# A change to a kernel

A Trainium2 kernel in raw Bass. Each change is traced through the code before it is run; then its result is given, and at the end why.

## The inputs

From the reference program:

~~~python
D_MODEL = 1024
BATCH = 1
SEQ = 256
DEPTH = 2
CTX_LEN = 256
GRID_W = 64
CONV_DIM = 512
CONV_K = 31
NA_HEADS = 8
HEAD_DIM = 64
NA_DIM = NA_HEADS * HEAD_DIM
NA_KH_MAX = 8
NA_KW = 16
ROPE_THETA = 10000.0
FFN_DIM = 2816
FFN_CONV_K = 3
N_BRANCH = 2
EPS = 1e-6
GLU_END = 2 * CONV_DIM
QKV_END = GLU_END + 3 * NA_DIM
IN_DIM = QKV_END + N_BRANCH * D_MODEL
N_MIXERS = 2
SB_HEADS = 16
SB_HEAD_DIM = D_MODEL // SB_HEADS
Q_BLOCK = 128
D_RNN = (D_MODEL * 5) // 4
LRU_BLOCKS = 10
LRU_BLOCK_W = D_RNN // LRU_BLOCKS
CONV_W = 4
LRU_C = 8.0
D_FF = ((8 * D_MODEL // 3 + 127) // 128) * 128
N_SUB = 3
MACARON_W = 0.5
N_SB_LAYERS = (DEPTH + 1) // 2
N_LRU_LAYERS = DEPTH // 2
_drawn_inputs = setup_inputs
def setup_inputs(seed=0):
    out = dict(first_inputs(seed))
    for name, value in second_inputs(seed + 1).items():
        if name != "x":
            out[name + "_2"] = value
    return out
def setup_inputs(seed=0):
    import zlib
    import numpy as np
    out = dict(_drawn_inputs(seed))
    spreads = {}
    factors = {'norm1_g': 8.0,
     'conv_dw_b': 6.096,
     'conv_ln_g': 8.0,
     'conv_ln_b': 8.0,
     'na_rpb': 8.0,
     'norm2_g': 5.443,
     'ffn_dw_b': 4.849,
     'lru_b_r_2': 7.524,
     'lru_b_i_2': 3.331,
     'final_norm_g_2': 2.803}
    for name, (base, spread) in spreads.items():
        noise = np.random.default_rng([zlib.crc32(name.encode()), seed]).standard_normal(out[name].shape)
        drawn = base * np.exp(spread * noise) if base else spread * noise
        out[name] = jnp.asarray(drawn.astype(out[name].dtype))
    for name, factor in factors.items():
        out[name] = (out[name] * factor).astype(out[name].dtype)
    return out
~~~

## The kernel

This version passes the check below. Parts that the changes do not touch are left out, as marked.

~~~python
from contextlib import ExitStack
from dataclasses import dataclass
import numpy as np
import concourse.bass as bass
from concourse import mybir
P = 128
D = 1024
T = 256
DC = D // P
GRID_W = 64
CONV_C, CONV_K = 4, 31
PAD = CONV_K // 2
UW = T + 2 * PAD + 2
HD = 64
NA_H, NA_C = 8, 4
SB_H = 16
FC = 22
FA = 12
RC = 10
LRU_SLAB = (3, 2)
LRU_PARTS = (range(0, 6), range(6, RC))
SLAB = 16 * P
# ... lines 23 to 26 left out
HALF = SLAB // 2
EPS = 1e-6
N_MOD_A, N_MOD_B = 6 * D // 256, 9 * D // 256
N_MOD = 2 * N_MOD_A + 2 * N_MOD_B
N_FIRST = 8
N_DOUBLE = N_MOD_A + 9
# ... lines 33 to 40 left out
def param_columns():
    at, n = {}, 0
# ... lines 43 to 50 left out
        at[name] = (n, k)
        n += k
    return at, n
PCOL, NPARAM = param_columns()
TCOL = {"ident": (0, 128), "ones": (128, 128), "ntri": (256, 128), "nones": (384, 128), "cos": (512, 256),
# ... lines 56 to 75 left out
def build(nc, a):
    plan = []
    def stage(kind, src, width, bodies, **kw):
        src = src if isinstance(src, tuple) else (src, src)
        width = width if isinstance(width, tuple) else (width, width)
        plan.append(("slabs", Stage(kind, src, width, bodies, **kw)))
# ... lines 82 to 97 stand in the diff
        norm(x, "a", l, 3, l * N_MOD_A + 20)
        stage("upa", a[f"w_up{l}"], SLAB, FC // 2, mods=l, arg=dict(l=l))
        for part in range(2):
            stage("down", a[f"w_down{l}{part}"], (FA, FC - FA)[part] * P, 4, kc=(FA, FC - FA)[part], mods=int(early),
                  arg=dict(x=x, kind="a", l=l, v=5, need=(l + 1) * N_MOD_A, part=part))
    def ffn_b(l, f, sub, mods=1):
# ... lines 104 to 136 left out
    of_kind, seen, before, n_h, n_bias, had_x = {}, {}, None, 0, 0, False
# ... lines 138 to 184 left out
    first = next(s for what, s in plan if what == "slabs")
    with ExitStack() as ctx:
        def sb(name, shape, dt=F32):
            return ctx.enter_context(nc.sbuf_tensor(name, shape, dt))
        def sem(name):
            return ctx.enter_context(nc.semaphore(name))
# ... lines 191 to 193 left out
        res = {"x": sb("x_res", [P, DC, T]), "ctx": sb("ctx_res", [P, DC, T])}
        h_hi = sb("h_hi", [P, DC, T], F32R)
        h_lo = sb("h_lo", [P, DC, T], F32R)
        e_at = -(-nc.sbuf_base // 32) * 32
        e_both = sb("e_both", [P, 2, FC, T], F32R)
        e_hi, e_lo = e_both[:, 0], e_both[:, 1]
# ... lines 200 to 205 stand in the diff
        cols = sb("cols", [P, 4, 8])
        small = sb("small", [P, 8, RC])
        arena = sb("arena", [P, 11392])
        bias = sb("bias", [P, 2, 2, 256])
        idle = sb("idle", [P, T], F32R)
# ... lines 211 to 219 left out
        dst = {"q": view(0, NA_C, T), "k": view(1024, NA_C, T), "kc": view(3072, NA_C, T),
# ... lines 221 to 233 left out
        nsq = view(0, DC, T)
# ... lines 235 to 237 left out
        l_i, l_t = e_plain[:, 0, RC:2 * RC, :], e_plain[:, 1, RC:2 * RC, :]
        assert free0 + 4096 <= 11392 and 3 * RC * T <= 11392 and 6144 + 2304 <= 11392
# ... lines 240 to 248 stand in the diff
            return par[:, at:at + n]
        def pview(name, k):
            at, n = PCOL[name]
            return par[:, at:at + n].rearrange("p (c k) -> p c k", k=k)
        def table(name):
            at, n = TCOL[name]
            return tab[:, at:at + n]
        raw_in = [[sem(f"raw_in{p}{f}") for f in range(2)] for p in range(2)]
        hi_ready, lo_ready = sem("hi_ready"), sem("lo_ready")
        half_done = sem("half_done")
# ... lines 259 to 265 stand in the diff
        updated = sem("updated")
        sq_ready, sq_added, sum_ready, log_ready, std_ready = (
            sem(k) for k in ("sq_ready", "sq_added", "sum_ready", "log_ready", "std_ready"))
        norm_ready, hn_hi, hn_lo = sem("norm_ready"), sem("hn_hi"), sem("hn_lo")
        norm_out = sem("norm_out")
        glu_sig, glu_mul = sem("glu_sig"), sem("glu_mul")
        q_copied, r_copied, q_roped, v_copied = (sem(k) for k in ("q_copied", "r_copied", "q_roped", "v_copied"))
        conv_tap = sem("conv_tap")
        ln_sum, ln_centred, ln_sq, ln_var, ln_ms, ln_std = (sem(f"ln_{k}") for k in
                                                            ("sum", "centred", "sq", "var", "ms", "std"))
        ln_scaled, ln_hi, ln_lo = sem("ln_scaled"), sem("ln_hi"), sem("ln_lo")
        bias_in = [sem("bias_in0"), sem("bias_in1")]
        att_s, att_max, att_exp, att_diag = sem("att_s"), sem("att_max"), sem("att_exp"), sem("att_diag")
        att_t, att_tc, att_o, att_hi, att_lo = (sem(f"att_{k}") for k in ("t", "tc", "o", "hi", "lo"))
        gate_copied = sem("gate_copied")
        gm_sig, gm_mul, gm_sum, gm_hi, gm_lo = (sem(f"gm_{k}") for k in ("sig", "mul", "sum", "hi", "lo"))
        up_lin, up_tap, up_silu, up_mul, up_hi, up_lo = (sem(f"up_{k}") for k in
                                                         ("lin", "tap", "silu", "mul", "hi", "lo"))
        upb_silu, upb_mul, upb_hi, upb_lo = (sem(f"upb_{k}") for k in ("silu", "mul", "hi", "lo"))
        st_z, st_ln, st_sp, st_r, st_v, st_w, st_o, st_hi, st_lo = (
            sem(f"st_{k}") for k in ("z", "ln", "sp", "r", "v", "w", "o", "hi", "lo"))
        lin_lin, lin_tap, lin_hi, lin_lo = (sem(f"lin_{k}") for k in ("lin", "tap", "hi", "lo"))
        lru_gates, lru_exp, lru_sq, lru_root, lru_y, lru_hi, lru_lo = (
            sem(f"lru_{k}") for k in ("gates", "exp", "sq", "root", "y", "hi", "lo"))
        stored, idle_set = sem("stored"), sem("idle_set")
# ... lines 291 to 316 left out
        def gate_chunks(b, p):
            at = sum(LRU_SLAB) * b + sum(LRU_SLAB[:p])
            return range(at, at + LRU_SLAB[p])
        def gate_sum(p, f, k):
            tile = (pb[0], ps_t)[f] if p == 0 else pb[1]
            return tile[:, k // 2 if p == 0 else f, T * (k % 2):T * (k % 2 + 1)]
        def wait_up(eng, s, value):
            if not isinstance(value, int) or value > 0:
# ... lines 325 to 331 stand in the diff
                    sp.dma_start(cact[:, 0, :], a["vectors"][:, 0:D]).then_inc(vec_in[0], 16)
                if k == 1:
                    sp.dma_start(res["ctx"][:], a["ctx"]).then_inc(setup_in[2], 16)
                if k == 3:
                    sp.dma_start(tab[:], a["tables"]).then_inc(setup_in[1], 16)
                    sp.dma_start(par[:], a["params"]).then_inc(setup_in[0], 16)
            def load(s, b, p):
                g, w = s.g0 + 2 * b + p, s.width[p] // 2
                j = b if s.kind == "lgate" else 2 * b + p
                for f in range(2):
                    wait_up(sp, lo_ready, 2 * g - 3 + f)
# ... lines 343 to 349 stand in the diff
            load(first, 0, 1)
            for what, s in plan:
                if what == "norm" and s["kind"] == "fa":
                    sp.wait_ge(att_max, NA_H * n_attn)
                    sp.dma_start(masks, a["masks"]).then_inc(masks_in, 16)
                if what != "slabs":
                    continue
                def body(b, is_first, last, s=s):
                    for p in range(2):
                        if not (s is first and is_first):
                            load(s, b, p)
                sweep(sp, s, body)
            for f in range(2):
                sp.wait_ge(norm_out, DC + 4 * (f + 1))
                sp.dma_start(a["y"][:, 4 * f:4 * f + 4, :], nsq[:, 4 * f:4 * f + 4, :]).then_inc(stored, 16)
# ... lines 365 to 385 stand in the diff
            def link(ins):
                chain[0] += 1
                ins.then_inc(act_chain, 1)
                act.wait_ge(act_chain, chain[0])
            def split_hi(nx, f):
                if nx is None:
                    return
                s, b, p = nx
                g, w = s.g0 + 2 * b + p, s.width[p] // 2
                act.wait_ge(raw_in[p][f], 16 * (s.g0 // 2) + 16 + 16 * b)
# ... lines 396 to 410 stand in the diff
                    act.wait_ge(eps_set, 1)
                    act.wait_ge(setup_in[2], 16)
                if n["first_x"]:
                    act.wait_ge(setup_in[3], 16)
                if not n["fused"]:
# ... lines 416 to 421 stand in the diff
                    act.wait_ge(vec_in[2], 16)
                    nc.scalar.activation(cact[:, 1, :], cact[:, 1, :], ACT.Silu).then_inc(c_ready, 1)
                if not n["fused"]:
                    act.preload_act_table_set("natural_log_exp_and_others")
                act.wait_ge(sum_ready, i + 1)
                nc.scalar.activation(nrm[:, 2, :], ps_t[:, 0, 0:T], ACT.Ln, bias=small[:, 0, 0:1], scale=1.0 / D)\
# ... lines 428 to 433 stand in the diff
                        nc.scalar.activation(h_hi[:, k, :], nsq[:, k, :], ACT.Identity, bias=cols[:, 1, k:k + 1])\
                            .then_inc(hn_hi, 1)
                if n["before"] is not None:
                    split_hi(late(n), 0)
            def do_glu(s):
# ... lines 439 to 444 stand in the diff
                        nc.scalar.activation(scr[:, p, 0, :], pb[p][:, 1, 0:T], ACT.Sigmoid).then_inc(glu_sig, 1)
                sweep(act, s, body)
            def do_q(s):
                r = s.arg
                def body(b, is_first, last):
# ... lines 450 to 455 stand in the diff
                            wait_up(act, q_roped, e - 1)
                            o = scr[:, p, :, :]
                        else:
                            o = dst[r["dst"]][:, j:j + 2, :]
                        nc.scalar.activation(o, pb[p][:, :, 0:T], ACT.Copy, scale=r["scale"])\
                            .then_inc(r_copied if r["rope"] else q_copied, 1)
                sweep(act, s, body)
            def do_v(s):
                def body(b, is_first, last):
# ... lines 465 to 470 stand in the diff
                            .then_inc(v_copied, 1)
# ... lines 472 to 474 left out
            def do_gate(s):
# ... lines 476 to 483 left out
                for h in range(NA_H + 2):
                    if h < NA_H:
# ... lines 486 to 488 left out
                        for t in range(2):
                            ins = nc.scalar.activation(att_p[:, h % 2, t, 0:keys], att_p[:, h % 2, t, 0:keys], ACT.Exp,
                                                       bias=small[:, 4 + h % 2, t:t + 1],
                                                       accum_out=small[:, 6 + h % 2, t:t + 1])
                        ins.then_inc(att_exp, 1)
                    if 1 <= h <= NA_H:
# ... lines 495 to 499 left out
                        nc.scalar.activation(
                            att_pt[:, k % 2, 0:nk, :].rearrange("p k (t q) -> p t k q", t=2),
                            ps_t[:, :, 0:keys].rearrange("p t (k q) -> p t k q", q=P), ACT.Copy).then_inc(att_tc, 1)
                        act.wait_ge(half_done, 2 * (s.g0 + j) + 2)
                        nc.scalar.activation(gates[:, :, j, :], pb[j % 2][:, 0, :].rearrange("p (c t) -> p c t", c=2),
                                             ACT.Copy).then_inc(gate_copied, 1)
                    if h >= 2:
# ... lines 507 to 509 left out
                        nc.scalar.activation(e_hi[r:r + HD, CONV_C + k // 2, :], ps_o[r:r + HD, k % 2, 0:T],
                                             ACT.Copy).then_inc(att_hi, 1)
# ... lines 512 to 516 left out
                    if h == LN_AT + 1:
                        act.wait_ge(ln_ms, i + 1)
                        link(nc.scalar.activation(ln_r[:, 2, :], ln_r[:, 0, :], ACT.Ln))
                        nc.scalar.activation(ln_r[:, 1, :], ln_r[:, 2, :], ACT.Exp, scale=-0.5).then_inc(ln_std, 1)
                for k in range(CONV_C):
                    act.wait_ge(ln_scaled, CONV_C * i + k + 1)
                    link(nc.scalar.activation(ln_y[:, k, :], cy[:, k, :], ACT.Silu, bias=pcol(f"ln_b{l}", k),
                                              scale=pcol(f"ln_g{l}", k)))
                    nc.scalar.activation(e_hi[:, k, :], ln_y[:, k, :], ACT.Copy).then_inc(ln_hi, 1)
                for f in range(4):
                    nc.scalar.activation(gates[:, :, 2 * f:2 * f + 2, :], gates[:, :, 2 * f:2 * f + 2, :],
                                         ACT.Sigmoid).then_inc(gm_sig, 1)
# ... lines 529 to 534 stand in the diff
                            act.wait_ge(gm_sum, 2 * s.e0 + k + 1)
                            nc.scalar.activation(e_hi[:, 8 + k, :], scr2[:, 0, f, :], ACT.Copy).then_inc(gm_hi, 1)
                sweep(act, s, body)
            def do_residual(s):
                x = res[s.arg["x"]]
                n = 2 if s.kind == "out" else 1
                def squares(j):
                    for q in range(n):
                        k = n * j + q
                        act.wait_ge(updated, s.x0 + k + 1)
# ... lines 545 to 550 stand in the diff
                            split_hi(following(s, b, p, last), 1)
                            squares(2 * b + p)
                        else:
                            prepare(split_hi, s, b, p, last)
# ... lines 555 to 558 left out
            def do_upa(s):
                l = s.arg["l"]
                taps, fb = pview(f"ffn_w{l}", 3), pview(f"ffn_b{l}", 1)
                def step(b, p, last, has_tail):
# ... lines 563 to 565 left out
                    if has_tail:
                        act.wait_ge(up_tap, 4 * e)
                        nc.scalar.activation(scr[:, 1 - p, 1, :], scr[:, 1 - p, 1, :], ACT.Silu).then_inc(up_silu, 1)
# ... lines 569 to 572 left out
                    nc.scalar.activation(scr[:, p, 1, :], pb[p][:, 1, 0:T], ACT.Identity,
                                         bias=fb[:, FC + j, :], scale=taps[:, FC + j, 1:2]).then_inc(up_lin, 1)
                    if has_tail:
                        act.wait_ge(up_mul, e)
                        nc.scalar.activation(e_hi[:, j - 1, :], scr[:, 1 - p, 0, :], ACT.Copy).then_inc(up_hi, 1)
# ... lines 578 to 669 left out
            def do_lru(n):
                early = LRU_PARTS[0].stop + 1
# ... lines 672 to 686 left out
        def _(dve):
            chain = [0]
            def link(ins):
                chain[0] += 1
                ins.then_inc(dve_chain, 1)
                dve.wait_ge(dve_chain, chain[0])
            def split_lo(nx, f):
                if nx is None:
                    return
                s, b, p = nx
                g, w = s.g0 + 2 * b + p, s.width[p] // 2
                at = slice(HALF * f, HALF * f + w)
# ... lines 699 to 720 stand in the diff
                if s.mods == 1:
# ... lines 722 to 742 stand in the diff
            link(nc.vector.reciprocal(u_, v_))
            link(nc.vector.tensor_tensor(u_, u_, e_, ALU.mult))
# ... lines 745 to 751 left out
            link(nc.vector.tensor_tensor(p_, p_, u_, ALU.add))
            link(nc.vector.tensor_scalar(small[:, 2, :], p_, 8.0, None, ALU.mult))
            link(nc.vector.tensor_scalar(small[:, 3, :], p_, -8.0, None, ALU.mult))
            nc.vector.memset(small[:, 0, :], EPS).then_inc(eps_set, 1)
            for g, f in ((0, 0), (0, 1), (1, 0)):
                split_lo((first, 0, g), f)
            def mod_vector(r, v, out, plus):
                if r["kind"] == "a":
# ... lines 760 to 766 stand in the diff
            def newton_rsqrt(ms, rough, t, r):
                link(nc.vector.tensor_tensor(t, ms, rough, ALU.mult))
                link(nc.vector.scalar_tensor_tensor(out=t, in0=t, scalar=-0.5, in1=rough, op0=ALU.mult, op1=ALU.mult))
                link(nc.vector.scalar_tensor_tensor(out=r, in0=t, scalar=1.5, in1=rough, op0=ALU.add, op1=ALU.mult))
            def norm_columns(n):
                kind, l, v = n["kind"], n["l"], n["v"]
                if kind in ("a", "b"):
                    wait_up(dve, hn_hi, DC * n["ih"])
                    mod_vector(n, v, 1, 0.0)
                    mod_vector(n, v + 1, 0, 1.0)
                    gain = {("a", 0): pcol(f"norm1{l}", 0, 8), ("a", 3): pcol(f"norm2{l}", 0, 8)}[(kind, v)] \
                        if kind == "a" else pcol(f"norm_b{l}", 8 * (v // 3), 8)
# ... lines 779 to 785 stand in the diff
                wait_up(dve, updated, n["x0"])
                link(nc.vector.scalar_tensor_tensor(out=t, in0=total, scalar=D * EPS, in1=rough, op0=ALU.add,
                                                    op1=ALU.mult))
# ... lines 789 to 794 stand in the diff
                        nc.vector.scalar_tensor_tensor(out=o, in0=x[:, k, :], scalar=pcol(f"final_{kind[1]}", k),
                                                       in1=nrm[:, 3, :], op0=ALU.mult, op1=ALU.mult)\
                            .then_inc(norm_out, 1)
                    if n["before"] is not None:
                        split_lo(late(n), 0)
                    return
                for k in range(DC):
# ... lines 802 to 804 left out
                for k in range(DC):
                    dve.wait_ge(hn_hi, DC * n["ih"] + k + 1)
                    nc.vector.scalar_tensor_tensor(out=h_lo[:, k, :], in0=nsq[:, k, :], scalar=cols[:, 1, k:k + 1],
                                                   in1=h_hi[:, k, :].bitcast(F32), op0=ALU.add,
                                                   op1=ALU.subtract).then_inc(hn_lo, 1)
                if n["before"] is not None:
                    split_lo(late(n), 0)
            def do_glu(s):
                pad_edges()
                def body(b, is_first, last):
                    for p in range(2):
                        j = 2 * b + p
                        prepare(split_lo, s, b, p, last)
# ... lines 818 to 823 left out
            def conv_piece(l, k0, i):
# ... lines 825 to 829 left out
                for n in range(n0, n1):
                    t, j = n // CONV_C, n % CONV_C
                    o, u = cy[:, j, :], u_pad[:, j, t:t + T]
                    if t == 0:
                        ins = nc.vector.tensor_scalar(o, u, w[:, j, 0:1], pcol(f"conv_b{l}", j), ALU.mult, ALU.add)
                    else:
                        dve.wait_ge(conv_tap, base + n - CONV_C + 1)
                        ins = nc.vector.scalar_tensor_tensor(out=o, in0=u, scalar=w[:, j, t:t + 1], in1=o,
# ... lines 838 to 868 left out
            def do_gate(s):
# ... lines 870 to 872 left out
                for h in range(NA_H + 2):
                    if h < NA_H:
                        dve.wait_ge(att_s, a0 + h + 1)
                        wait_up(dve, att_t, a0 + h - 1)
                        for t in range(2):
# ... lines 878 to 882 left out
                            ins = nc.vector.tensor_copy(att_p[:, h % 2, t, keys - 256:keys],
# ... lines 884 to 1129 left out
            def lru_scan(f):
                part = LRU_PARTS[f]
                at = slice(part.start, part.stop)
                dve.wait_ge(lru_root, f + 1)
                link(nc.vector.tensor_tensor(l_i[:, at, :], l_i[:, at, :], l_t[:, at, :], ALU.mult))
                for j in part:
                    ins = nc.vector.tensor_tensor_scan(l_x[:, j, :], l_r[:, j, :], l_i[:, j, :], 0.0,
# ... lines 1137 to 1159 left out
            def do_lru(n):
                early = LRU_PARTS[0].stop + 1
# ... lines 1162 to 1175 left out
        def _(pe):
            ones = table("ones")
            pe.wait_ge(setup_in[1], 16)
            pe.wait_ge(idle_set, 1)
            def mm3(out, l, r, start, stop):
# ... lines 1181 to 1186 stand in the diff
            def freed(s, b, p):
                j = 2 * b + p
                return {"glu": lambda: (glu_mul, s.e0 + j + 1), "q": lambda: (q_copied, s.e0 + j + 1),
                        "qr": lambda: (r_copied, s.e0 + j + 1), "v": lambda: (v_copied, s.e0 + j + 1),
                        "gate": lambda: (gate_copied, s.e0 + j + 1), "merge": lambda: (gm_mul, 2 * (s.e0 + j + 1)),
# ... lines 1192 to 1194 left out
            def chunks(s, b, p, f):
# ... lines 1196 to 1198 left out
                if s.kind == "out":
                    at = 8 if s.arg["kind"] == "a" else 0
                    return [(e_hi[:, at + k, :], e_lo[:, at + k, :]) for k in range(DC)]
                if s.kind == "down":
                    at, n = FA if part == 1 else 0, s.kc // 2
# ... lines 1204 to 1236 left out
            def half(s, b, p, f, is_first):
                g = s.g0 + 2 * b + p
                pe.wait_ge(lo_ready, 2 * g + f + 1)
                if s.kind == "v":
                    for k in range(4 * f, 4 * f + 4):
                        for t in range(2):
                            x = [h[:, k, t * P:(t + 1) * P] for h in (h_hi, h_lo)]
                            w = [v[:, p, 256 * k:256 * (k + 1)] for v in (w_hi, w_lo)]
                            ins = mm3(pb[p][:, t, 0:256], x, w, k == 0, k == DC - 1)
                else:
                    xs = chunks(s, b, p, f)
                    n, one = len(xs), s.kind == "down"
                    for k, x in enumerate(xs):
# ... lines 1250 to 1266 left out
                        ins = mm3(o, (w_hi[:, p, c:c + P], w_lo[:, p, c:c + P]), x, start, stop)
                ins.then_inc(half_done, 1)
            def slab_after_norm(s):
                ih = s.after["ih"]
                pe.wait_ge(lo_ready, 2 * s.g0 + 2)
                for k in range(DC):
                    pe.wait_ge(hn_hi, DC * ih + k + 1)
# ... lines 1274 to 1277 left out
                for k in range(DC):
                    pe.wait_ge(hn_lo, DC * ih + k + 1)
                    for f in range(2):
                        c = HALF * f + P * k
                        ins = nc.tensor.matmul(pb[0][:, f, 0:T], w_hi[:, 0, c:c + P], h_lo[:, k, :], start=False,
                                               stop=k == DC - 1)
                        if k == DC - 1:
                            ins.then_inc(half_done, 1)
# ... lines 1286 to 1291 stand in the diff
                            slab_after_norm(s)
                        else:
                            for f in range(2):
# ... lines 1295 to 1300 stand in the diff
                    sum_squares(n["i"], DC - 2, False, False)
                    ins = sum_squares(n["i"], DC - 1, False, True)
                else:
# ... lines 1304 to 1309 stand in the diff
            def do_gate(s):
                n_ = s.arg
                i, is_ctx, a0 = n_["i"], n_["ctx"], NA_H * n_["i"]
# ... lines 1313 to 1317 left out
                for h in range(NA_H + 2):
                    j, k1, k2 = h - 1, h - 1, h - 2
                    slab = 1 <= h <= NA_H
                    if h < NA_H:
                        wait_up(pe, att_max, a0 + h)
                        c, r = h // 2, HD * (h % 2)
                        for t in range(2):
                            q = dst["q"][r:r + HD, c, t * P:(t + 1) * P]
                            keys = [dst["kc"]] if is_ctx else [dst["k"], dst["kc"]]
                            for n_k, k_ in enumerate(keys):
                                ins = nc.tensor.matmul(pb[t][:, 1, T * n_k:T * (n_k + 1)], q, k_[r:r + HD, c, :],
                                                       start=True, stop=True)
                        ins.then_inc(att_s, 1)
                    if slab:
# ... lines 1332 to 1335 left out
                        for t in range(2):
                            for q in range(nk):
                                ins = nc.tensor.matmul(ps_t[:, t, q * P:(q + 1) * P],
# ... lines 1339 to 1341 left out
                    if h == LN_AT:
                        pe.wait_ge(conv_tap, CONV_C * CONV_K * (i + 1))
                        for k in range(CONV_C):
                            ins = nc.tensor.matmul(ps_o[:, 0, T:2 * T], ones, cy[:, k, :], start=k == 0,
                                                   stop=k == CONV_C - 1)
                        ins.then_inc(ln_sum, 1)
                    if h == LN_AT + 1:
                        for k in range(CONV_C):
                            pe.wait_ge(ln_sq, 2 * i + k // 2 + 1)
                            ins = nc.tensor.matmul(ps_o[:, 1, T:2 * T], ones, ln_y[:, k, :], start=k == 0,
# ... lines 1352 to 1355 left out
                    if h >= 2:
# ... lines 1357 to 1359 left out
                        for q in range(nk):
                            v = (dst["vc"] if is_ctx else dst["v"])[:, q, HD * k2:HD * (k2 + 1)] if q < 2 else \
                                dst["vc"][:, q - 2, HD * k2:HD * (k2 + 1)]
                            ins = nc.tensor.matmul(ps_o[r:r + HD, k2 % 2, 0:T], v, att_pt[:, k2 % 2, q, :],
# ... lines 1364 to 1417 left out
def _rows(v):
    return v.reshape(-1, P).T
# ... lines 1420 to 1423 left out
def _tables():
    t = np.zeros((P, NTAB), np.float32)
    def put(name, v):
        at, n = TCOL[name]
# ... lines 1428 to 1455 left out
def arrays_of(i):
    a = {"x": _fmajor(i["x"][0]), "ctx": _fmajor(i["ctx"][0])}
    par = np.zeros((P, NPARAM), np.float32)
    def put(name, v):
        at, n = PCOL[name]
        par[:, at:at + n] = v
    mod, bias = [], []
    for l in range(2):
# ... lines 1464 to 1490 left out
            a[f"w_dn{l}{f}1"] = _pack(i["ffn_w_down_2"][l, f][FA * P:], range(8), 1)
# ... lines 1492 to 1499 stand in the diff
    a["w_sbv"] = _pack_wide(qkv[:, 2048:])
    a["w_sbo"] = _pack(i["sb_w_o_2"][0], range(8), 2)
    a["w_lin"] = _pack(i["lru_w_in_2"][0], _pairs(RC, RC), 2)
    lg = np.stack([i["lru_w_r_2"][0], i["lru_w_i_2"][0]]).reshape(2, -1, sum(LRU_SLAB), P, P)
    for p, at in enumerate((slice(0, LRU_SLAB[0]), slice(LRU_SLAB[0], None))):
# ... lines 1505 to 1527 left out
~~~

## The check

Each version is built for the chip and then run in the instruction-level simulator with its race detector on. The run must end, and the outputs must be finite and agree with the reference within bounds. A version can fail by a data race, a semaphore race, a deadlock, NaN or inf, wrong values, a read of memory that it has not written, or a refusal by the build. The simulator fills memory that was never written with NaN and refuses most reads of bytes that still belong to an earlier tile. The race detector takes semaphore waits and drains, with what follows from them, as order. Queue order serves between TensorE's matmuls and transposes, except in the row-tile case below; on another engine it does not order a compute instruction's write after an earlier compute instruction's read, whatever the distance. It also counts as data races, when nothing orders them, two engines on one PSUM bank and 32-partition quadrant, reads included; two matmuls from different row tiles of one tiling mode into one bank and quadrant; and two Pool instructions in which different Q7 cores both read or both write the same 16 partitions, the cores being counted from each operand's start partition. A wait on an engine's compute instruction covers its earlier compute instructions. Most reads of SBUF or PSUM bytes last written under another tensor's name are refused, padding included.

## Change 1, to the kernel above

~~~diff
--- before.py
+++ after.py
@@ -82,16 +82,15 @@
     def norm(x, kind, l, v, need, dest="h"):
         plan.append(("norm", dict(x=x, kind=kind, l=l, v=v, need=need, dest=dest)))
     def layer_a(l, x):
-        dbl = l == 0 and x == "ctx"
         norm(x, "a", l, 0, l * N_MOD_A + 8)
         early = l == 0 and x == "ctx"
-        stage("glu", a[f"w_glu{l}"], SLAB, 2, mods=1)
+        stage("glu", a[f"w_glu{l}"], SLAB, 2, mods=1 + early)
         rope = x == "x"
         qk = "qr" if rope else "q"
-        stage(qk, a[f"w_q{l}"], SLAB, 1, mods=int(l == 0), arg=dict(dst="q", rope=rope, scale=HD ** -0.5, conv=(l, 0, 2)))
-        stage(qk, a[f"w_k{l}"], SLAB, 1, mods=int(early), arg=dict(dst="k" if rope else "kc", rope=rope, scale=1.0, conv=(l, 2, 4)))
+        stage(qk, a[f"w_q{l}"], SLAB, 1, mods=2 if early else int(l == 0), arg=dict(dst="q", rope=rope, scale=HD ** -0.5, conv=(l, 0, 2)))
+        stage(qk, a[f"w_k{l}"], SLAB, 1, mods=2 * early, arg=dict(dst="k" if rope else "kc", rope=rope, scale=1.0, conv=(l, 2, 4)))
         stage("v", a[f"w_v{l}"], SLAB, 1, mods=int(early), arg=dict(dst="v" if rope else "vc", conv=(l, 4, 6), heads=NA_H))
-        stage("gate", a[f"w_gate{l}"], SLAB, 4, mods=int(l == 0), arg=dict(l=l, ctx=x == "ctx"))
+        stage("gate", a[f"w_gate{l}"], SLAB, 4, mods=int(l == 0 and not early), arg=dict(l=l, ctx=x == "ctx"))
         stage("merge", a[f"w_merge{l}"], SLAB, 2, mods=1 + (l == 0))
         stage("out", a[f"w_out{l}"], SLAB, 2, mods=1 + (l == 0),
               arg=dict(x=x, kind="a", l=l, v=2, need=l * N_MOD_A + 12))
@@ -200,6 +199,7 @@
         e_plain = nc.alloc_sbuf_tensor_at("e_plain", [P, 2, FC, T], F32, offset=e_at)
         modraw = sb("modraw", [P, 2, D])
         cact = sb("cact", [P, 2, D])
+        ccol = sb("ccol", [P, DC, 2])
         modcol = sb("modcol", [P, 2, 2 * N_MOD])
         par = sb("par", [P, NPARAM])
         tab = sb("tab", [P, NTAB])
@@ -240,9 +240,9 @@
         mod_first = [e_plain[:, e, DC * k:DC * (k + 1), :].rearrange("p a b -> p (a b)")
                      .rearrange("p (c k) -> p c k", c=2) for e in range(2) for k in range(2)] \
             + [view(9216, 2, D), modraw[:]]
-        unused = res["x"][:, 0:4, :].rearrange("p a b -> p (a b)")
         pb = [ctx.enter_context(nc.psum_tensor(f"bank_pair{k}", [P, 2, 512], F32)) for k in range(2)]
         ps_t = ctx.enter_context(nc.psum_tensor("ps_t", [P, 2, 512], F32))
+        ps_mod = ps_t[:, 1, 0:4]
         ps_o = ctx.enter_context(nc.psum_tensor("ps_o", [P, 2, 512], F32))
         def pcol(name, k=0, n=1):
             at = PCOL[name][0] + k
@@ -259,7 +259,7 @@
         setup_in = [sem(f"setup_in{k}") for k in range(4)]
         first_in = [sem(f"first_in{k}") for k in range(N_FIRST)]
         mod_in = [sem("mod_in0"), sem("mod_in1")]
-        mod_done, mod_ctx_done = sem("mod_done"), sem("mod_ctx_done")
+        mod_mm, mod_done = sem("mod_mm"), sem("mod_done")
         vec_in = [sem(f"vec_in{k}") for k in range(3)]
         c_ready, masks_in, eps_set = sem("c_ready"), sem("masks_in"), sem("eps_set")
         dve_chain, act_chain = sem("dve_chain"), sem("act_chain")
@@ -325,7 +325,7 @@
                 eng.wait_ge(s, value)
         @block.sync
         def _(sp):
-            sp.dma_start(cact[:, 1, :], a["vectors"][:, D:2 * D]).then_inc(vec_in[1], 16)
+            sp.dma_start(ccol[:], a["vector_cols"]).then_inc(vec_in[1], 16)
             for k in range(6):
                 sp.dma_start(mod_first[k], a["w_mod"][k].rearrange("p (c k) -> p c k", c=2)).then_inc(first_in[k], 16)
                 if k == 0:
@@ -343,7 +343,7 @@
                     sp.dma_start(raw[:, p, HALF * f:HALF * f + w], s.src[p][j, :, w * f:w * (f + 1)])\
                       .then_inc(raw_in[p][f], 16)
             for k in (6, 7):
-                sp.wait_ge(mod_done, 2 * (k - 5))
+                sp.wait_ge(mod_mm, 2 * (k - 5))
                 sp.dma_start(mod_first[k - 6], a["w_mod"][k].rearrange("p (c k) -> p c k", c=2))\
                   .then_inc(first_in[k], 16)
             load(first, 0, 0)
@@ -365,21 +365,22 @@
             sp.wait_ge(stored, 32)
         @block.gpsimd
         def _(pool):
-            def load_mod(m, c, used):
-                pool.wait_ge(mod_done, used)
+            def load_mod(m, c, freed, used):
+                pool.wait_ge(freed, used)
                 nc.gpsimd.dma_start(modraw[:, c, :], a["w_mod"][m, :, D * c:D * (c + 1)]).then_inc(mod_in[c], 16)
             nc.gpsimd.memset(idle[:].bitcast(F32), 0.0).then_inc(idle_set, 1)
             for c in range(2):
-                load_mod(N_FIRST, c, 2 * 5 + c + 1)
+                load_mod(N_FIRST, c, mod_mm, 2 * 5 + c + 1)
+            nc.gpsimd.dma_start(res["x"][:], a["x"]).then_inc(setup_in[3], 16)
+            nc.gpsimd.dma_start(cact[:, 1, :], a["vectors"][:, D:2 * D]).then_inc(vec_in[2], 16)
             with pool.Fori(N_FIRST + 1, N_DOUBLE) as m:
                 for c in range(2):
-                    load_mod(m, c, 2 * m - 1 + c)
-            pool.wait_ge(mod_ctx_done, 2 * N_DOUBLE)
-            nc.gpsimd.dma_start(res["x"][:], a["x"]).then_inc(setup_in[3], 16)
-            nc.gpsimd.dma_start(cact[:, 1, :], a["vectors"][:, 2 * D:3 * D]).then_inc(vec_in[2], 16)
-            with pool.Fori(N_DOUBLE, N_MOD) as m:
+                    load_mod(m, c, mod_mm, 2 * m - 1 + c)
+            for c in range(2):
+                load_mod(N_DOUBLE, c, mod_done, 2 * N_DOUBLE)
+            with pool.Fori(N_DOUBLE + 1, N_MOD) as m:
                 for c in range(2):
-                    load_mod(m, c, 2 * m - 1 + c)
+                    load_mod(m, c, mod_done, 2 * m - 1 + c)
         @block.scalar
         def _(act):
             chain = [0]
@@ -396,15 +397,26 @@
                 wait_up(act, half_done, 2 * g - 3 + f)
                 nc.scalar.activation(w_hi[:, p, HALF * f:HALF * f + w], raw[:, p, HALF * f:HALF * f + w], ACT.Copy)\
                     .then_inc(hi_ready, 1)
-            for v in (1, 0):
-                act.wait_ge(vec_in[v], 16)
-                nc.scalar.activation(cact[:, v, :], cact[:, v, :], ACT.Silu).then_inc(c_ready, 1)
+            act.wait_ge(vec_in[1], 16)
+            nc.scalar.activation(ccol[:], ccol[:], ACT.Silu).then_inc(c_ready, 1)
+            act.wait_ge(vec_in[0], 16)
+            nc.scalar.activation(cact[:, 0, :], cact[:, 0, :], ACT.Silu).then_inc(c_ready, 1)
             act.wait_ge(setup_in[0], 16)
             lam = pcol("lru_lam", 0, RC)
             link(nc.scalar.activation(small[:, 0, :], lam, ACT.Abs))
             nc.scalar.activation(small[:, 1, :], small[:, 0, :], ACT.Exp, scale=-1.0).then_inc(c_ready, 1)
             for g, f in ((0, 0), (0, 1), (1, 0)):
                 split_hi((first, 0, g), f)
+            def mod_copy(m):
+                act.wait_ge(mod_mm, 2 * m + 2)
+                nc.scalar.activation(modcol[:, :, bass.ds(2 * m, 2)], ps_mod.rearrange("p (c v) -> p v c", c=2), ACT.Copy)\
+                    .then_inc(mod_done, 2)
+            def mod_copies(s, b, p):
+                if s.m0 < N_DOUBLE:
+                    if s.mods == 2:
+                        mod_copy(s.m0 + 2 * b + p)
+                    if s.mods == 1 and p == 1:
+                        mod_copy(s.m0 + b)
             def do_norm(n):
                 i, x = n["i"], res[n["x"]]
                 if i == 0:
@@ -416,6 +428,9 @@
                     wait_up(act, updated, n["x0"])
                     wait_up(act, hn_lo, DC * n["ih"])
                     wait_up(act, norm_out, DC * n["outs"])
+                    if i == 0:
+                        for m in range(2):
+                            mod_copy(m)
                     for k in range(DC):
                         nc.scalar.activation(nsq[:, k, :], x[:, k, :], ACT.Square).then_inc(sq_ready, 1)
                 if n["x"] == "x" and n["kind"] == "a" and (n["l"], n["v"]) == (0, 3):
@@ -428,6 +443,9 @@
                     .then_inc(log_ready, 1)
                 act.wait_ge(log_ready, i + 1)
                 nc.scalar.activation(nrm[:, 1, :], nrm[:, 2, :], ACT.Exp, scale=-0.5).then_inc(std_ready, 1)
+                if i == 0:
+                    for m in range(2, N_FIRST):
+                        mod_copy(m)
                 if n["dest"] == "h":
                     for k in range(DC):
                         act.wait_ge(norm_ready, DC * n["ih"] + k + 1)
@@ -439,6 +457,7 @@
                 def body(b, is_first, last):
                     for p in range(2):
                         g, e = s.g0 + 2 * b + p, s.e0 + 2 * b + p
+                        mod_copies(s, b, p)
                         prepare(split_hi, s, b, p, last)
                         act.wait_ge(half_done, 2 * g + 2)
                         wait_up(act, glu_mul, e - 1)
@@ -450,6 +469,7 @@
                     for p in range(2):
                         g, e = s.g0 + 2 * b + p, s.e0 + 2 * b + p
                         j = 2 * (2 * b + p)
+                        mod_copies(s, b, p)
                         prepare(split_hi, s, b, p, last)
                         act.wait_ge(half_done, 2 * g + 2)
                         if r["rope"]:
@@ -465,6 +485,7 @@
                     for p in range(2):
                         g = s.g0 + 2 * b + p
                         j = 256 * (2 * b + p)
+                        mod_copies(s, b, p)
                         prepare(split_hi, s, b, p, last)
                         act.wait_ge(half_done, 2 * g + 2)
                         nc.scalar.activation(dst[s.arg["dst"]][:, :, j:j + 256], pb[p][:, :, 0:T], ACT.Copy)\
@@ -529,6 +550,7 @@
             def do_merge(s):
                 def body(b, is_first, last):
                     for p in range(2):
+                        mod_copies(s, b, p)
                         prepare(split_hi, s, b, p, last)
                         for f in range(2):
                             k = 2 * (2 * b + p) + f
@@ -545,6 +567,7 @@
                         nc.scalar.activation(nsq[:, k, :], x[:, k, :], ACT.Square).then_inc(sq_ready, 1)
                 def body(b, is_first, last):
                     for p in range(2):
+                        mod_copies(s, b, p)
                         if s.norm_i is None:
                             prepare(split_hi, s, b, p, last)
                         elif last and p == 1:
@@ -699,22 +722,8 @@
                 dve.wait_ge(hi_ready, 2 * g + f + 1)
                 nc.vector.tensor_tensor(w_lo[:, p, at], raw[:, p, HALF * f:HALF * f + w], w_hi[:, p, at].bitcast(F32),
                                         ALU.subtract).then_inc(lo_ready, 1)
-            def columns(m, tile, v, vec, in_place, arrived=None, halves=(0, 1)):
-                done = (mod_done, mod_ctx_done)[v]
-                for c in halves:
-                    if arrived is not None:
-                        dve.wait_ge(mod_in[c], arrived)
-                    if not in_place:
-                        wait_up(dve, done, 2 * m + c)
-                    nc.vector.scalar_tensor_tensor(out=tile[:, c, :] if in_place else unused, in0=tile[:, c, :],
-                                                   scalar=1.0, in1=cact[:, vec, :], op0=ALU.mult, op1=ALU.mult,
-                                                   accum_out=modcol[:, v, bass.ds(2 * m + c, 1)]).then_inc(done, 1)
             def mods(s, b, p):
-                if s is first and b == 0:
-                    for m in range(2 + 3 * p, 5 + 3 * p):
-                        columns(m, mod_first[m % 6], 0, 0, True)
-                    if p == 1:
-                        one_mod(s.m0, s.m0)
+                if s.m0 < N_DOUBLE:
                     return
                 if s.mods == 2:
                     one_mod(s.m0 + 2 * b + p, s.m0)
@@ -722,21 +731,16 @@
                     one_mod(s.m0 + b, s.m0, (p,))
             def one_mod(m, m0, halves=(0, 1)):
                 at = m if isinstance(m, int) else m0
-                if at < N_DOUBLE:
-                    columns(m, modraw, 1, 1, False, 16 * (m - N_FIRST + 1), halves)
-                if at >= 2 * N_MOD_A:
-                    dve.wait_ge(c_ready, 4)
-                columns(m, modraw, 0, int(at >= 2 * N_MOD_A), True, 16 * (m - N_FIRST + 1), halves)
+                vec = int(at >= 2 * N_MOD_A)
+                dve.wait_ge(c_ready, 4 if vec else 2)
+                for c in halves:
+                    dve.wait_ge(mod_in[c], 16 * (m - N_FIRST + 1))
+                    nc.vector.scalar_tensor_tensor(out=modraw[:, c, :], in0=modraw[:, c, :], scalar=1.0,
+                                                   in1=cact[:, vec, :], op0=ALU.mult, op1=ALU.mult,
+                                                   accum_out=modcol[:, 0, bass.ds(2 * m + c, 1)]).then_inc(mod_done, 1)
             def pad_edges():
                 link(nc.vector.memset(u_pad[:, :, 0:PAD], 0.0))
                 link(nc.vector.memset(u_pad[:, :, PAD + T:UW], 0.0))
-            dve.wait_ge(c_ready, 1)
-            for m in range(N_FIRST):
-                dve.wait_ge(first_in[m], 16)
-                columns(m, mod_first[m % 6], 1, 1, False)
-                if m < 2:
-                    dve.wait_ge(c_ready, 2)
-                    columns(m, mod_first[m % 6], 0, 0, True)
             dve.wait_ge(c_ready, 3)
             e_, u_, v_, p_ = small[:, 1, :], small[:, 2, :], small[:, 3, :], small[:, 0, :]
             link(nc.vector.tensor_scalar(v_, e_, 2.0, None, ALU.add))
@@ -760,7 +764,7 @@
                     base, bcol, w = 48 * r["l"], pcol(f"b_ada{r['l']}", 8 * v, 8), 1 if r["x"] == "ctx" else 0
                 else:
                     base, bcol, w = 96 + 72 * r["l"], pcol(f"mod_b{r['l']}", 8 * v, 8), 0
-                dve.wait_ge(mod_ctx_done if w else mod_done, 2 * r["need"])
+                dve.wait_ge(mod_done, 2 * r["need"])
                 src = modcol[:, w, base + 8 * v:base + 8 * v + 8]
                 link(nc.vector.scalar_tensor_tensor(out=cols[:, out, :], in0=src, scalar=plus, in1=bcol,
                                                     op0=ALU.add, op1=ALU.add))
@@ -779,7 +783,7 @@
                     link(nc.vector.tensor_tensor(cols[:, 0, :], cols[:, 0, :], gain, ALU.mult))
             def do_norm(n):
                 i, x, kind = n["i"], res[n["x"]], n["kind"]
-                if not n["fused"]:
+                if not n["fused"] and i > 0:
                     norm_columns(n)
                 total, rough, t, r = ps_t[:, 0, 0:T], nrm[:, 1, :], nrm[:, 2, :], nrm[:, 3, :]
                 dve.wait_ge(std_ready, i + 1)
@@ -789,6 +793,8 @@
                 link(nc.vector.scalar_tensor_tensor(out=t, in0=t, scalar=-0.5 / D, in1=rough, op0=ALU.mult,
                                                     op1=ALU.mult))
                 link(nc.vector.scalar_tensor_tensor(out=r, in0=t, scalar=1.5, in1=rough, op0=ALU.add, op1=ALU.mult))
+                if i == 0:
+                    norm_columns(n)
                 if n["dest"] != "h":
                     for k in range(DC):
                         o = x[:, k, :] if n["dest"] == "x" else nsq[:, k, :]
@@ -1181,6 +1187,28 @@
                 nc.tensor.matmul(out, l[0], r[0], start=start, stop=False)
                 nc.tensor.matmul(out, l[0], r[1], start=False, stop=False)
                 return nc.tensor.matmul(out, l[1], r[0], start=False, stop=stop)
+            def pe_mod(m, tile, halves=(0, 1), arrived=None):
+                for c in halves:
+                    if arrived is not None:
+                        pe.wait_ge(mod_in[c], arrived)
+                    if c == 0:
+                        wait_up(pe, mod_done, 2 * m)
+                    for k in range(DC):
+                        ins = nc.tensor.matmul(ps_mod[:, 2 * c:2 * c + 2], tile[:, c, P * k:P * (k + 1)], ccol[:, k, :],
+                                               start=k == 0, stop=k == DC - 1)
+                    ins.then_inc(mod_mm, 1)
+            def mods(s, b, p):
+                if s.m0 < N_DOUBLE:
+                    if s.mods == 2:
+                        m = s.m0 + 2 * b + p
+                        pe_mod(m, modraw, (0, 1), 16 * (m - N_FIRST + 1))
+                    if s.mods == 1:
+                        m = s.m0 + b
+                        pe_mod(m, modraw, (p,), 16 * (m - N_FIRST + 1))
+            def first_mods(ms):
+                for m in ms:
+                    pe.wait_ge(first_in[m], 16)
+                    pe_mod(m, mod_first[m % 6])
             def sum_squares(i, k, start, stop):
                 pe.wait_ge(sq_ready, DC * i + k + 1)
                 return nc.tensor.matmul(ps_t[:, 0, 0:T], ones, nsq[:, k, :], start=start, stop=stop)
@@ -1286,6 +1314,7 @@
             def do_slabs(s):
                 def body(b, is_first, last):
                     for p in range(2):
+                        mods(s, b, p)
                         operands_ready(s, b, p, is_first)
                         free_banks(s, b, p, is_first)
                         if s.after is not None and is_first and p == 0:
@@ -1295,6 +1324,9 @@
                                 half(s, b, p, f, is_first)
                 sweep(pe, s, body)
             def do_norm(n):
+                if n["i"] == 0:
+                    pe.wait_ge(c_ready, 1)
+                    first_mods(range(0, 2))
                 if n["fused"]:
                     pe.wait_ge(sq_added, ADDS * (n["fused_i"] + 1))
                     sum_squares(n["i"], 0, True, False)
@@ -1304,6 +1336,8 @@
                     for k in range(DC):
                         ins = sum_squares(n["i"], k, k == 0, k == DC - 1)
                 ins.then_inc(sum_ready, 1)
+                if n["i"] == 0:
+                    first_mods(range(2, N_FIRST))
                 if n["dest"] != "y":
                     for k in range(IDLE_MM):
                         nc.tensor.matmul(ps_o[:, 1, 0:T], idle[:, 0:P], idle[:], start=True, stop=True)
@@ -1492,8 +1526,11 @@
         bias.append(_relative_bias(i["na_rpb"][l]))
     a["w_mod"] = np.concatenate([_pack_rows(i["w_ada"][l]) for l in range(2)]
                                 + [_pack_rows(i["mod_w_2"][l]) for l in range(2)], 0)
-    vectors = np.concatenate([i["c"][0], i["c_ctx"], i["c_2"][0]])
-    a["vectors"] = np.ascontiguousarray(np.broadcast_to(vectors, (P, 3 * D)))
+    for m in range(N_DOUBLE):
+        w = i["w_ada"][m // N_MOD_A][:, 256 * (m % N_MOD_A):256 * (m % N_MOD_A + 1)]
+        a["w_mod"][m] = w.reshape(DC, P, 2, P).transpose(1, 2, 0, 3).reshape(P, 2 * D)
+    a["vectors"] = np.ascontiguousarray(np.broadcast_to(np.concatenate([i["c"][0], i["c_2"][0]]), (P, 2 * D)))
+    a["vector_cols"] = np.ascontiguousarray(np.stack([_rows(i["c"][0]), _rows(i["c_ctx"])], 2))
     qkv = i["sb_w_qkv_2"][0]
     a["w_sbq"] = _pack(qkv, range(8), 2)
     a["w_sbk"] = _pack(qkv, range(8, 16), 2)
~~~

### Trace

1. The diff in its own order.
   - Stage counts: `glu`, `q`, `k` and `gate` change how many modulation blocks they carry; `dbl` goes.
   - SBUF: new `ccol` [P, 8, 2], 64 bytes per partition.
   - PSUM: `ps_mod = ps_t[:, 1, 0:4]` appears in the second bank of `ps_t`; the SBUF view `unused` of `res["x"]` goes.
   - Semaphores: `mod_ctx_done` goes; `mod_mm` is new (PE, +1 per half); `mod_done` now gets +2 from ACT, later +1 from DVE.
   - SP: loads `vector_cols` into `ccol`; the reloads k = 6, 7 wait on `mod_mm`.
   - Pool: `load_mod` takes the semaphore to wait on; `x` and the second vector load earlier.
   - ACT: Silu on `ccol`; `mod_copy` and `mod_copies` are added in norm 0, glu, q, v, merge and residual.
   - DVE: the double product and the eight first blocks go; `norm_columns` of norm 0 moves later.
   - PE: `pe_mod`, `mods` and `first_mods` are added.
   - Host: `w_mod` is repacked for m < 33, and `vectors` becomes two rows.

2. Do the block counts still meet N_DOUBLE = 24 + 9 = 33? Start at 8. Context layer 0: glu 2 bodies × 2 = 4 (8 to 11), q 2 (12, 13), k 2 (14, 15), v 1 (16), gate 0, merge 4 (17 to 20), out 4 (21 to 24), upa 0, down 4 + 4 (25 to 32). That ends at 33. The old stages gave 2+1+1+1+4+4+4 = 17 before upa, and the new ones give 4+2+2+1+0+4+4 = 17. The counts agree.

3. Does the matmul give the old values? The host lays out `[p, c, k, i] = W[128k + p, 256m + 128c + i]`. The stationary operand is `tile[:, c, P*k:P*(k+1)]` and the moving one `ccol[:, k, :]`, with v = 0 for `c` and v = 1 for `c_ctx`. As lhsT.T @ rhs, partition i of columns 2c + v receives output 256m + 128c + i for vector v. `p (c v) -> p v c` puts it in `modcol[:, v, 2m + c]`, and `mod_vector` reads w = 1 for ctx. The values are right. Operands are fp32 in SBUF, output fp32 in PSUM, both legal for TensorE.

4. Could `start` of half 1 spoil half 0, both being in one bank? The Trainium skill's PSUM page states that first_mm clears written-bits over the whole bank and quadrants but leaves data. Half 0 has finished its eight matmuls by then and accumulates nothing more, so its data stays.

5. Bank sharing on `ps_t[:, 1]`: sums of squares use `ps_t[:, 0]`, another bank. Attention uses both banks, but gate of the early stage carries no block now. Before gate, ACT runs `mod_copy(16)` ahead of its `att_exp` work, so a PE wait that follows from the exponentials covers it; the exact wait ahead of the transposes is in left-out lines. Nothing printed shows a conflict.

6. Can ACT and DVE increments of `mod_done` meet one wait in either order? Pool loads block 33 after `mod_done >= 66`, all 33 ACT copies. DVE's first increment waits on `mod_in[c] >= 16 * 26 = 416`, which only that load completes. ACT's increments precede DVE's, and this closes.

7. The first trips now, across four queues. SP issues `ccol`, then first blocks 0 to 5, then:
   `for k in (6, 7): sp.wait_ge(mod_mm, 2 * (k - 5))`
   so k = 6 needs `mod_mm >= 2` and k = 7 needs `mod_mm >= 4`. Only afterwards comes `load(first, 0, 0)`, followed by `load(first, 0, 1)`.

8. PE: the start waits are the tables and `idle_set`, both supplied. Norm 0 waits `c_ready >= 1`, then runs `first_mods(range(0, 2))`. For m = 0, `wait_up(pe, mod_done, 0)` is skipped; `first_in[0]` arrives, two halves run, `mod_mm` = 2. For m = 1, `if c == 0: wait_up(pe, mod_done, 2 * m)` waits `mod_done >= 2`. At this point `mod_mm` is 2, SP has passed k = 6, and SP sits at `mod_mm >= 4`.

9. Who brings `mod_done` to 2? ACT's `mod_copy(0)` alone; DVE's increments start at block 33. Its first call is in `do_norm`, under `if i == 0: for m in range(2): mod_copy(m)`. What stands ahead of it on the ACT queue? The two Silus (`vec_in[1]`, `vec_in[0]`, both issued by SP early), the Abs and Exp after `setup_in[0]`, issued at k = 3, and then
   `for g, f in ((0, 0), (0, 1), (1, 0)): split_hi((first, 0, g), f)`.

10. `split_hi` for (first, 0, 0), f = 0: `first.g0` is 0, so `act.wait_ge(raw_in[p][f], 16 * (s.g0 // 2) + 16 + 16 * b)` is `raw_in[0][0] >= 16`. Is there another source for that semaphore? The printed increment is inside `load`, and the call that reaches it first is `load(first, 0, 0)`, placed on SP after the k = 7 wait. So ACT is held there and never reaches `do_norm`.

11. The ring is therefore:
    - SP at `mod_mm >= 4` needs PE's block 1;
    - PE at `mod_done >= 2` needs ACT's `mod_copy(0)`;
    - ACT at `raw_in[0][0] >= 16` needs SP's load.

    Could Pool or DVE break it? Pool waits `mod_mm >= 11` in its first `load_mod`, and increments only `idle_set`, `mod_in`, `setup_in[3]` and `vec_in[2]` in the printed lines. DVE's opening `split_lo` waits `hi_ready`, which ACT's stuck copy supplies. Neither one helps. In the old code DVE formed the products of blocks 0 and 1 before its own splits, waiting only on `c_ready` and `first_in`; the removed block carried that independence.

12. Does timing matter? All three waits lie in straight queue order with fixed values, and block 1 cannot be finished without block 0's copy. Every schedule reaches the same stop, before any norm result or output exists. Races and wrong values beyond that stop are overtaken by it. The forecast is a hang at the start: SP, PE and ACT will wait on one another for ever.

Verdict before the run: it deadlocks (chance of passing: 3 in 100).

### Result

The version deadlocked.

~~~text
DeadlockException: Deadlock detected!
simulate(): machine quiescent with 49 timeline(s) still parked — deadlock:
  core 0 I-13276: parked on SemWait { wait: SyncWait { sync_type: semaphore, id: 122, ant_name: Some("mod_done"), wait_mode: sem_ge_imm, wait_value: Some(2), wait_reg: None }, receive_overhead_ns: 29 }
  core 0 I-2129: parked on SemWait { wait: SyncWait { sync_type: semaphore, id: 121, ant_name: Some("mod_mm"), wait_mode: sem_ge_imm, wait_value: Some(11), wait_reg: None }, receive_overhead_ns: 8 }
  core 0 I-2195: parked on SemWait { wait: SyncWait { sync_type: semaphore, id: 100, ant_name: Some("raw_in00"), wait_mode: sem_ge_imm, wait_value: Some(16), wait_reg: None }, receive_overhead_ns: 8 }
[cut]
~~~

## Trying a fix

Steps 7 to 11 already hold the fault. The message's `mod_done` >= 2 is PE at block 1, `raw_in00` >= 16 is ACT at its first split, and `mod_mm` >= 11 is Pool's bystander wait. SP's `mod_mm` >= 4 is not in the printed part. `mod_copy(0)` must precede the splits.

~~~diff
--- before.py
+++ after.py
@@ -406,10 +406,12 @@
             link(nc.scalar.activation(small[:, 0, :], lam, ACT.Abs))
             nc.scalar.activation(small[:, 1, :], small[:, 0, :], ACT.Exp, scale=-1.0).then_inc(c_ready, 1)
-            for g, f in ((0, 0), (0, 1), (1, 0)):
-                split_hi((first, 0, g), f)
             def mod_copy(m):
                 act.wait_ge(mod_mm, 2 * m + 2)
                 nc.scalar.activation(modcol[:, :, bass.ds(2 * m, 2)], ps_mod.rearrange("p (c v) -> p v c", c=2), ACT.Copy)\
                     .then_inc(mod_done, 2)
+            for m in range(2):
+                mod_copy(m)
+            for g, f in ((0, 0), (0, 1), (1, 0)):
+                split_hi((first, 0, g), f)
             def mod_copies(s, b, p):
                 if s.m0 < N_DOUBLE:
@@ -429,7 +431,4 @@
                     wait_up(act, hn_lo, DC * n["ih"])
                     wait_up(act, norm_out, DC * n["outs"])
-                    if i == 0:
-                        for m in range(2):
-                            mod_copy(m)
                     for k in range(DC):
                         nc.scalar.activation(nsq[:, k, :], x[:, k, :], ACT.Square).then_inc(sq_ready, 1)
~~~

`mod_copy(0)` now needs only PE's block 0, which waits on early loads and `c_ready` >= 1. Block 1 then brings `mod_mm` to 4, SP issues the slab loads, and the splits run. Blocks 2 to 7 meet their copies after `std_ready`, ahead of the wait for `mod_done` >= 16. The counts are unchanged. The remaining risk is a fault further on that the hang hid, likely around the bank of `ps_mod` or in left-out stage bodies. Chance of passing: 82 in 100.

The patched version passed the check.

The pass confirms that the ring is gone and that the hidden fault the forecast feared did not show; the patched version was not run on a chip. It cures the fault and keeps the change. "`mod_copy(0)` must precede the splits" is too strong: both first slab loads ahead of SP's k = 6, 7 loop would also break the ring by the printed waits (not run). Moving `mod_copy(1)` too was not tested alone; it puts the splits behind block 1, which the loads already follow.

## Why change 1 failed

The deciding rule comes from the code: each queue executes its waits in order, so a copy that a load depends on through PE and SP cannot stand behind that load's own consumer. Before the change DVE raised `mod_done` for blocks 0 and 1 ahead of its own splits. The same waits would hang a chip (not run); the Trainium skill's hang page names an unsatisfiable set of semaphore waits as a usual cause.

The trace in hindsight. The forecast was right. Steps 7 to 10 decided it, and step 11 assembled the ring.

Step 11 has one false clause: the removed DVE block was "waiting only on `c_ready` and `first_in`". `columns` also ran `if not in_place: wait_up(dve, done, 2 * m + c)`, a wait on `mod_ctx_done`. DVE's own earlier increments met it, so the old order still held.

The recounts agree: 8 + 17 + 8 = 33, 2 · 33 = 66, 16 · 26 = 416, and 2 · 5 + 0 + 1 = 11 for Pool.

Step 10's `first.g0` of 0 rested on left-out lines; the wait value 16 in the message fits it. Step 5's cover before the transposes also rested on left-out lines, and the patched version's pass shows that the checker found no conflict there.

To carry over. When a result moves from one engine to another, list every wait already ahead of the new producer on its queue, and follow each to its supplier. Here a copy placed behind weight splits fed, through PE, the wait that held back those weights' load.
